# A change to a kernel

A Trainium2 kernel in raw Bass. Each change is traced through the code before it is run; then its result is given, and at the end why.

## The inputs

From the reference program:

~~~python
D_MODEL = 1024
BATCH = 1
SEQ = 128
DEPTH = 1
DEC_BATCH = 1
DEC_SEQ = 512
PAST_LEN = 128
GRID_W = 64
N_HEADS = 8
QK_DIM = 64
V_DIM = 2 * QK_DIM
QK_COLS = N_HEADS * 2 * QK_DIM
V_COLS = N_HEADS * V_DIM
AXIS_DIM = QK_DIM // 2
ROPE_BASE = 10000.0
CONV_W = D_MODEL
CONV_K = 3
N_GROUPS = 4
EXPERTS_PER_GROUP = 4
N_EXPERTS = N_GROUPS * EXPERTS_PER_GROUP
TOP_K = 2
D_EXPERT = 512
Q_BLOCK = 128
IN_COLS = 3 * CONV_W + 2 * QK_COLS + V_COLS + 2 * D_MODEL
EPS = 1e-6
kernel_name = "hybrid_diffusion_conv_diffattn_hmoe_step"
_drawn_inputs = setup_inputs
def setup_inputs(seed: int = 0) -> dict:
    key = jax.random.key(seed)
    ks = jax.random.split(key, 32)
    f32 = jnp.float32
    def nrm(k, shape, scale=1.0):
        return jax.random.normal(k, shape, f32) * scale
    d = D_MODEL
    return {
        "x_prompt": nrm(ks[0], (BATCH, SEQ, d)),
        "x_sample": nrm(ks[1], (DEC_BATCH, DEC_SEQ, d)),
        "cache_k": nrm(ks[2], (DEC_BATCH, DEPTH, PAST_LEN, N_HEADS, 2, QK_DIM)),
        "cache_v": nrm(ks[3], (DEC_BATCH, DEPTH, PAST_LEN, N_HEADS, V_DIM)),
        "c": nrm(ks[4], (DEC_BATCH, d)),
        "c_ctx": nrm(ks[5], (d,)),
        "w_ada": nrm(ks[6], (DEPTH, d, 6 * d), d ** -0.5),
        "b_ada": nrm(ks[7], (DEPTH, 6 * d), 0.02),
        "norm1_g": 1.0 + nrm(ks[8], (DEPTH, d), 0.02),
        "w_in": nrm(ks[9], (DEPTH, d, IN_COLS), d ** -0.5),
        "conv_w": nrm(ks[10], (DEPTH, CONV_K, CONV_W), CONV_K ** -0.5),
        "w_conv_out": nrm(ks[11], (DEPTH, CONV_W, d), CONV_W ** -0.5),
        "q_norm_g": 1.0 + nrm(ks[12], (DEPTH, QK_DIM), 0.02),
        "k_norm_g": 1.0 + nrm(ks[13], (DEPTH, QK_DIM), 0.02),
        "lambda_q1": nrm(ks[14], (DEPTH, QK_DIM), 0.1),
        "lambda_k1": nrm(ks[15], (DEPTH, QK_DIM), 0.1),
        "lambda_q2": nrm(ks[16], (DEPTH, QK_DIM), 0.1),
        "lambda_k2": nrm(ks[17], (DEPTH, QK_DIM), 0.1),
        "subln_g": 1.0 + nrm(ks[18], (DEPTH, V_DIM), 0.02),
        "w_attn_out": nrm(ks[19], (DEPTH, V_COLS, d), V_COLS ** -0.5),
        "w_o": nrm(ks[20], (DEPTH, d, d), d ** -0.5),
        "norm2_g": 1.0 + nrm(ks[21], (DEPTH, d), 0.02),
        "w_grp": nrm(ks[22], (DEPTH, d, N_GROUPS), d ** -0.5),
        "b_grp": nrm(ks[23], (DEPTH, N_GROUPS), 0.01),
        "w_exp": nrm(ks[24], (DEPTH, d, N_EXPERTS), d ** -0.5),
        "b_exp": nrm(ks[25], (DEPTH, N_EXPERTS), 0.01),
        "w1": nrm(ks[26], (DEPTH, N_EXPERTS, d, D_EXPERT), d ** -0.5),
        "w3": nrm(ks[27], (DEPTH, N_EXPERTS, d, D_EXPERT), d ** -0.5),
        "w2": nrm(ks[28], (DEPTH, N_EXPERTS, D_EXPERT, d), D_EXPERT ** -0.5),
    }
def setup_inputs(seed=0):
    import zlib
    import numpy as np
    out = dict(_drawn_inputs(seed))
    spreads = {}
    factors = {'q_norm_g': 6.288,
     'k_norm_g': 2.826,
     'lambda_q1': 8.0,
     'lambda_q2': 4.457,
     'lambda_k2': 3.253,
     'subln_g': 13.319,
     'b_grp': 15.51,
     'b_exp': 14.283,
     'cache_k': 8.0,
     'cache_v': 8.0,
     'norm2_g': 3.943}
    for name, (base, spread) in spreads.items():
        noise = np.random.default_rng([zlib.crc32(name.encode()), seed]).standard_normal(out[name].shape)
        drawn = base * np.exp(spread * noise) if base else spread * noise
        out[name] = __import__('jax').numpy.asarray(drawn.astype(out[name].dtype))
    for name, factor in factors.items():
        out[name] = (out[name] * factor).astype(out[name].dtype)
    return out
~~~

## The kernel

This version passes the check below. Parts that the changes do not touch are left out, as marked.

~~~python
import math
from contextlib import ExitStack
import numpy as np
import concourse.bass as bass
from concourse import mybir
P = 128
D = 1024
N_LAT = 512
N_CTX = 128
T = N_LAT + N_CTX
NT = T // P
CTX = NT - 1
KT = D // P
HEADS = 8
QK = 64
# ... lines 16 to 20 left out
EXPERTS = 16
EGROUPS = 4
FF = 512
SLOTS = 128
SLOT_BITS = 7
CHUNKS = T // SLOTS
CH = 4096
PAIR_ROWS = 1024
PAIRS_ALL = 2 * PAIR_ROWS
W_SLOTS = 4
# ... lines 31 to 41 left out
ROWS = sum(n for _, n in ROW.values())
# ... lines 43 to 86 left out
    last = NT - 1
# ... lines 88 to 99 left out
XG = 4
def last_use(name):
    kind, n = name
# ... lines 103 to 106 left out
    if kind in ("conv", "attn"):
        return INDEX[({"conv": "cv", "attn": "at"}[kind], 4 * n + 3)]
    what, part = divmod(n, 2)
# ... lines 110 to 114 left out
def build(nc, io):
    f32, i32, u32 = mybir.dt.float32, mybir.dt.int32, mybir.dt.uint32
    ALU, ACT, AX = mybir.AluOpType, mybir.ActivationFunctionType, mybir.AxisListType.X
    mult, add, sub = ALU.mult, ALU.add, ALU.subtract
    with ExitStack() as ctx:
        def sb(name, cols, dt=f32, rows=P):
            return ctx.enter_context(nc.sbuf_tensor(name, [rows, cols], dt))
        def sem(name):
            return ctx.enter_context(nc.semaphore(name))
        ring = sb("weight_ring", W_SLOTS * CH)
        x_sb = sb("x", NT * D)
        cols = sb("cols", COLS)
        rows = sb("rows", ROWS)
        mod = sb("mod", 96)
        rwts = sb("router_weights", KT * 20)
        ident = sb("ident", P)
        ones = sb("ones", P)
        tri = sb("tri", P)
        silu_c = sb("silu_c", 16)
# ... lines 134 to 140 stand in the diff
        ropeS = sb("ropeS", 2 * 4 * 64)
        eps = sb("eps", 1)
        neglam = sb("neglam", 8)
        qkstat = sb("qkstat", 2 * 16)
        sm = sb("softmax_stats", 4 * 8)
        ostat = sb("ostat", 2 * NT * HEADS)
# ... lines 147 to 153 stand in the diff
        meta = sb("expert_counts", 48, i32)
        arena = sb("arena", 10240 + 17408)
        Z = 10240
        def at(off, n, rows_=P):
            return arena[0:rows_, off:off + n]
        hT = at(0, KT * T).rearrange("p (k t) -> p k t", k=KT)
        o_tok = at(5120, NT * D).rearrange("p (i n) -> p i n", i=NT)
        qT = at(Z, 2560).rearrange("p (h t) -> p h t", h=GROUP_HEADS)
        kT = at(Z + 2560, 3072).rearrange("p (h t) -> p h t", h=GROUP_HEADS)
        v_sb = at(Z + 5632, 3072).rearrange("p (i n) -> p i n", i=NT + 1)
        prob = [at(Z + 8704 + 1280 * b, 1280).rearrange("p (c k) -> p c k", c=2) for b in range(2)]
        amix = [at(Z + 11264 + 640 * b, 640) for b in range(2)]
        aT = [at(Z + 12544 + 640 * b, 640) for b in range(2)]
        qk_n = [at(Z + 13824 + 512 * b, 512) for b in range(2)]
        qk_s = [at(Z + 14848 + 512 * b, 512) for b in range(2)]
        qk_r = [at(Z + 15872 + 512 * b, 512) for b in range(2)]
# ... lines 170 to 175 stand in the diff
        PADW = T + 4
        t_cc = [at(Z + 10240 + 640 * b, 640) for b in range(2)]
        t_m = [at(Z + 11520 + PADW * b, PADW) for b in range(2)]
        t_cv = [at(Z + 12808 + 642 * b, 642) for b in range(2)]
        gate1 = at(Z + 10240, 2048).rearrange("p (v n) -> p v n", v=2)
        t_gc = at(Z + 14336, 640)
        t_ga = at(Z + 14976, 640)
        t_at = at(Z + 15616, 640)
        t_wo = at(Z + 16256, 512)
        mod2 = at(0, 4096).rearrange("p (s v n) -> p s v n", s=2, v=2)
        h2 = at(Z + 5120, NT * D).rearrange("p (i n) -> p i n", i=NT)
# ... lines 187 to 192 left out
        e_less, e_exp = at(Z + 15392, NT), at(Z + 15397, NT)
        sums = at(Z + 15402, 2 * NT)
        logitT = [at(Z + 15424 + P * b, P, 20) for b in range(2)]
        counts, over, scan, scan2 = at(Z + 15680, 16), at(Z + 15696, 16), at(Z + 15712, 32), at(Z + 15744, 32)
        down = [at(5120, CH), at(Z + 10240, CH)]
        slot_hot = [at(4096 + 512 * b, 2 * SLOTS).rearrange("p (j s) -> p j s", j=2) for b in range(2)]
        pair_hot = [at(4352 + 512 * b, 2 * EXPERTS * CHUNKS).rearrange("p (j e) -> p j e", j=2) for b in range(2)]
        xg = [at(1024 * b, 1024) for b in range(XG)]
        xgT = at(4096, 1024).rearrange("p (k s) -> p k s", k=KT)
# ... lines 202 to 212 stand in the diff
        def col(name):
# ... lines 214 to 220 stand in the diff
            return w[:, 512 * n:512 * (n + 1)].rearrange("(k p) n -> p k n", p=P)
        def up_src(w, e):
            return w[e].rearrange("(k p) n -> p k n", p=P)
        def down_src(e):
            return io["w2"][e].rearrange("(k p) n -> p k n", p=P)
        s_cols, s_rows, s_rope, s_rwts = sem("cols_loaded"), sem("rows_loaded"), sem("rope_loaded"), sem("router_loaded")
        s_x = sem("x_loaded")
        s_kc = [sem(f"cached_k_loaded{g}") for g in range(GROUPS)]
        s_vc = [sem(f"cached_v_loaded{g}") for g in range(GROUPS)]
        s_w = [sem(f"weights_loaded{s}") for s in range(W_SLOTS)]
        s_job = sem("psum_job_done")
        s_emptied = {"dve": sem("emptied_by_dve"), "act": sem("emptied_by_act")}
        s_pool, s_dve, s_act = sem("pool_steps"), sem("dve_steps"), sem("act_steps")
        s_const = sem("constants_made")
        s_silu, s_siluc = sem("silu_act"), sem("silu_c_made")
        s_mod1 = sem("mod1_ready")
        s_xss, s_xsd, s_xrs, s_xn = sem("x_squares"), sem("x_sqrt"), sem("x_rstd"), sem("xn_ready")
        s_lamx, s_lame = sem("lam_sums"), sem("lam_exp")
        s_ropek = sem("rope_tables")
        s_sq, s_ss, s_sd, s_zn, s_m1, s_zr = (sem(n) for n in ("qk_squares", "qk_sums", "qk_sqrt", "qk_normed", "qk_cos_part", "qk_roped"))
        s_nk, s_nv = sem("new_k_stored"), sem("new_v_stored")
        s_tail = sem("first_scores_tail")
        s_scores, s_max, s_exp, s_mix = sem("scores"), sem("maxes"), sem("exps"), sem("mixed_probs")
        s_aTp, s_aT, s_pv, s_o = sem("probs_transposed"), sem("probsT_copied"), sem("pv_done"), sem("o_copied")
        s_oss, s_osd, s_on = sem("o_squares"), sem("o_sqrt"), sem("o_normed")
        s_rowpack, s_rowsT, s_rowsout = sem("rowpack_ready"), sem("rowsT_copied"), sem("rows_stored")
        s_g1rows, s_m2rows, s_g2rows = sem("gate1_rows"), sem("mod2_rows"), sem("gate2_rows")
        s_uT, s_ccp = sem("conv_ready"), sem("cc_ready")
        s_gc, s_ga, s_mixT = sem("gate_conv"), sem("gate_attn"), sem("merged")
        s_x2 = sem("x2_ready")
        s_x2ss, s_x2sum, s_x2sd, s_h2, s_h2out = sem("x2_squares"), sem("x2_sums"), sem("x2_sqrt"), sem("h2_ready"), sem("h2_stored")
        s_rpart = sem("router_bias_parts")
        s_rexp_in, s_rexp, s_mask, s_hot = sem("route_exp_in"), sem("route_exp"), sem("masks_ready"), sem("one_hots_ready")
        s_ramp, s_table, s_pairs, s_meta = sem("ramp_made"), sem("table_summed"), sem("slot_pairs_ready"), sem("meta_ready")
        s_slot = sem("slot_tokens_ready")
# ... lines 256 to 268 stand in the diff
            eng.wait_ge(s_emptied[who], count)
        def job_done(eng, kind, n):
            eng.wait_ge(s_job, INDEX[(kind, n)] + 1)
        def job_psum(kind, n):
            return pair[INDEX[(kind, n)] % PAIRS]
        def more_chunks(eng, body):
            eng.wait_ge(s_meta, 1)
            total = eng.value_load(meta[0:1, 32:33], min_val=0, max_val=EXPERTS * CHUNKS)
# ... lines 277 to 284 left out
        def _(sp):
            sp.dma_start(cols[:, :], io["cols"]).then_inc(s_cols, 16)
            sp.dma_start(rows[:, :], io["rows"].to_broadcast([P, ROWS])).then_inc(s_rows, 16)
# ... lines 288 to 292 left out
            sp.dma_start(x_sb[:, 0:4 * D].rearrange("p (i n) -> p i n", i=4), io["x_sample"].rearrange("(i p) n -> p i n", p=P)).then_inc(s_x, 16)
            sp.dma_start(x_sb[:, 4 * D:], io["x_prompt"]).then_inc(s_x, 16)
            for n in range(1, 4):
                load_chunk(n)
            sp.dma_start(ropet, io["rope"]).then_inc(s_rope, 16)
            sp.dma_start(rwts[:, :], io["w_route"]).then_inc(s_rwts, 16)
# ... lines 299 to 301 left out
            sp.dma_start(rows_dram, rowpackT[:, :]).then_inc(s_rowsout, 16)
            sp.wait_ge(s_rowsout, 16)
# ... lines 304 to 314 left out
                for v in range(2):
                    mod_row(mod2[:, s, v, :], 2 * (s + 1) + v).then_inc(s_m2rows, 16)
            def load_gate_up(e, b):
                for j, w in enumerate((io["w1"], io["w3"])):
                    sp.dma_start(gu_slot[2 * b + j].rearrange("p (k n) -> p k n", k=KT), up_src(w, e)).then_inc(s_wgu[b], 16)
# ... lines 320 to 328 stand in the diff
            load_down(0, 0)
            emptied(sp, INDEX[("wo", 2 * NT - 1)])
            load_down(1, 1)
            sp.wait_ge(s_h2out, 16 * NT)
            for v in range(2):
                mod_row(gate2[:, v, :], 6 + v).then_inc(s_g2rows, 16)
            with sp.Fori(0, (EXPERTS - 2) // 2) as it:
# ... lines 336 to 363 stand in the diff
        def _(pool):
            steps = [0]
            def link(ins):
                steps[0] += 1
                ins.then_inc(s_pool, 1)
                pool.wait_ge(s_pool, steps[0])
            nc.gpsimd.memset(ones[:, :], 1.0).then_inc(s_const, 1)
            link(nc.gpsimd.memset(ident[:, :], 0.0))
            nc.gpsimd.affine_select(out=ident[:, :], in_=ident[:, :], compare_op=ALU.not_equal, fill=1.0, base=0,
                                    pattern=[[-1, P]], channel_multiplier=1).then_inc(s_const, 1)
            link(nc.gpsimd.memset(tri[:, :], 0.0))
            nc.gpsimd.affine_select(out=tri[:, :], in_=tri[:, :], compare_op=ALU.is_ge, fill=1.0, base=0,
                                    pattern=[[-1, P]], channel_multiplier=1).then_inc(s_const, 1)
            nc.gpsimd.iota(ramp[:, :], pattern=[[1, P]], base=0, channel_multiplier=0).then_inc(s_ramp, 1)
            for z in range(2 * NT * GROUPS):
                g, zz = divmod(z, 2 * NT)
                which, i = divmod(zz, NT)
                b = z % 2
                if zz == 0:
                    if g:
                        emptied(pool, INDEX[("kcT", g - 1)])
                        pool.wait_ge(s_pv, 20 * g)
                    pool.dma_start(kc, io["cache_k"][:, GW * g:GW * (g + 1)]).then_inc(s_kc[g], 16)
                    pool.dma_start(v_sb[:, 4, :], io["cache_v"][:, GW * g:GW * (g + 1)]).then_inc(s_vc[g], 16)
# ... lines 388 to 392 left out
                if i == CTX:
# ... lines 394 to 396 left out
                    if which == 1:
                        pool.wait_ge(s_zr, z + 1)
                        pool.dma_start(io["new_k"][:, GW * g:GW * (g + 1)], qk_r[b]).then_inc(s_nk, 16)
                    continue
                src = qk_n[b].rearrange("p (s x a f) -> p s x a f", s=8, x=2, a=2)
                dst = qk_r[b].rearrange("p (s x a f) -> p s x a f", s=8, x=2, a=2)
                sin = ropeS[:, 256 * which + 64 * i:256 * which + 64 * (i + 1)].rearrange("p (x a f) -> p x a f", x=2, a=2)
                nc.gpsimd.tensor_tensor(dst[:, :, :, 0, :], src[:, :, :, 1, :], sin[:, :, 0, :].unsqueeze(1).to_broadcast([P, 8, 2, 16]), mult)
                link(nc.gpsimd.tensor_tensor(dst[:, :, :, 1, :], src[:, :, :, 0, :], sin[:, :, 1, :].unsqueeze(1).to_broadcast([P, 8, 2, 16]), mult))
                pool.wait_ge(s_m1, z + 1 - (z // 5))
# ... lines 407 to 441 stand in the diff
        def _(act):
            A = nc.scalar.activation
            def evict(kind, n, out, in_, func=ACT.Copy):
                job_done(act, kind, n)
                return A(out, in_, func).then_inc(s_emptied["act"], 1)
# ... lines 447 to 451 left out
            A(silu_c[:, :], col("cT"), ACT.Silu).then_inc(s_siluc, 1)
            act.wait_ge(s_x, 32)
            for i in range(NT):
                A(xn[:, i, :], x_sb[:, D * i:D * (i + 1)], ACT.Square, accum_out=stat[:, i:i + 1]).then_inc(s_xss, 1)
            act.wait_ge(s_xss, NT)
            act.wait_ge(s_const, 4)
            A(stat[:, NT:2 * NT], stat[:, 0:NT], ACT.Sqrt, bias=eps[:, :], scale=1.0 / D).then_inc(s_xsd, 1)
            act.wait_ge(s_xrs, 1)
            for i in range(NT):
                A(xn[:, i, :], x_sb[:, D * i:D * (i + 1)], ACT.Copy, scale=stat[:, 2 * NT + i:2 * NT + i + 1]).then_inc(s_xn, 1)
# ... lines 462 to 471 left out
            A(neglam[:, 2:4], neglam[:, 0:2], ACT.Exp).then_inc(s_lame, 1)
            def qk_stats(z):
# ... lines 474 to 477 left out
                A(qk_s[b], job_psum("qk", z)[:, 0:512], ACT.Square).then_inc(s_sq, 1)
                act.wait_ge(s_ss, z + 1)
                A(qkstat[:, 16 * b + 8:16 * b + 16], qkstat[:, 16 * b:16 * b + 8], ACT.Sqrt, bias=eps[:, :], scale=1.0 / QK).then_inc(s_sd, 1)
            def qkT_copy(z):
# ... lines 482 to 484 left out
                if which == 0:
                    dst = qT[:, :, P * i:P * (i + 1)]
                else:
                    off = P * i if i < CTX else KEYS
                    dst = kT[:, :, off:off + P]
                evict("qkT", z, dst, src)
            for g in range(GROUPS):
# ... lines 492 to 508 left out
                act.dma_start(io["new_v"][:, GW * g:GW * (g + 1)], v_sb[:, 5, :]).then_inc(s_nv, 16)
                def probs_T(n):
# ... lines 511 to 515 left out
                    A(aT[n % 2][:, 0:w], psum[:, 3072:3072 + w], ACT.Copy).then_inc(s_aT, 1)
# ... lines 517 to 533 left out
            evict("rowsT", 0, rowpackT[:, :], job_psum("rowsT", 0)[0:64, 0:P])
            act.wait_ge(s_emptied["act"], EMPTIED[INDEX[("rowsT", 0)]][1])
            act.sem_inc(s_rowsT, 1)
            act.wait_ge(s_oss, 1)
            A(ostat[:, 40:80], ostat[:, 0:40], ACT.Sqrt, bias=eps[:, :], scale=1.0 / P).then_inc(s_osd, 1)
            for n in range(KT):
                if n >= 2:
# ... lines 541 to 546 stand in the diff
                A(oT[:, 4 * half:4 * half + 4, P * i:P * (i + 1)], job_psum("oT", j)[:, 0:512].rearrange("p (h t) -> p h t", h=4),
                  ACT.Copy, scale=rowpack[:, 0:1]).then_inc(s_emptied["act"], 1)
            for n in range(KT):
                if n >= 1:
                    emptied(act, INDEX[("cv", n - 1)])
                evict("gc", n, t_gc, job_psum("gc", n)[:, 0:T], ACT.Sigmoid)
# ... lines 553 to 555 left out
            for j in range(2 * NT):
                i, half = divmod(j, 2)
                act.wait_ge(s_x2, j + 1)
                A(h2[:, i, 512 * half:512 * (half + 1)], x_sb[:, D * i + 512 * half:D * i + 512 * (half + 1)], ACT.Square,
                  accum_out=stat[:, j:j + 1]).then_inc(s_x2ss, 1)
                evict("x2T", j, x2T[:, i, 4 * half:4 * half + 4, :], job_psum("x2T", j)[:, 0:512].rearrange("p (k t) -> p k t", k=4))
                if half:
                    act.wait_ge(s_x2sum, i + 1)
                    A(stat[:, 3 * NT + i:3 * NT + i + 1], stat[:, 2 * NT + i:2 * NT + i + 1], ACT.Sqrt, bias=eps[:, :],
                      scale=1.0 / D).then_inc(s_x2sd, 1)
                    evict("logitT", i, logitT[i % 2], job_psum("logitT", i)[0:20, 0:P])
            act.wait_ge(s_h2, NT)
            act.dma_start(h2_dram[P * CTX:P * NT, :], h2[:, CTX, :]).then_inc(s_h2out, 16)
# ... lines 569 to 574 stand in the diff
            def gate(k):
                act.wait_ge(s_gu, k + 1)
                A(sg, psum[:, 1024:1536], ACT.Silu).then_inc(s_sg, 1)
# ... lines 578 to 615 stand in the diff
            V = nc.vector
            steps = [0]
            def link(ins):
                steps[0] += 1
                ins.then_inc(s_dve, 1)
                dve.wait_ge(s_dve, steps[0])
            V.memset(eps[:, :], EPS).then_inc(s_const, 1)
            dve.wait_ge(s_xsd, 1)
            V.reciprocal(stat[:, 2 * NT:3 * NT], stat[:, NT:2 * NT]).then_inc(s_xrs, 1)
            def ada_copy(n):
                job_done(dve, "adaT", n)
                V.tensor_tensor(mod[:, 8 * n:8 * n + 8].rearrange("p (n v) -> p n v", v=2),
                                job_psum("adaT", n)[:, 0:8].rearrange("p (n v) -> p n v", v=2),
                                col("b_ada")[:, 4 * n:4 * n + 4].unsqueeze(2).to_broadcast([P, 4, 2]), add).then_inc(s_emptied["dve"], 1)
# ... lines 630 to 632 left out
            V.scalar_tensor_tensor(out=a1[:, :].rearrange("p (k v) -> p k v", v=2), in0=mod[:, 16:32].rearrange("p (k v) -> p k v", v=2),
                                   scalar=1.0, in1=col("g1").unsqueeze(2).to_broadcast([P, KT, 2]), op0=add, op1=mult).then_inc(s_mod1, 1)
# ... lines 635 to 644 left out
            V.reduce_sum(neglam[:, 0:2], qk_s[0][:, 0:128].rearrange("p (a n) -> p a n", a=2), axis=AX).then_inc(s_lamx, 1)
# ... lines 646 to 662 left out
            def qk_norm(z):
# ... lines 664 to 668 left out
                V.reduce_sum(ss, qk_s[b].rearrange("p (s d) -> p s d", d=QK), axis=AX).then_inc(s_ss, 1)
# ... lines 670 to 683 left out
            for g in range(GROUPS):
# ... lines 685 to 693 left out
                def mix(n):
# ... lines 695 to 702 left out
                    V.scalar_tensor_tensor(out=amix[n % 2][:, 0:w], in0=prob[n % 2][:, 1, 0:w], scalar=st[:, 2:3],
                                           in1=prob[n % 2][:, 0, 0:w], op0=mult, op1=add).then_inc(s_mix, 1)
                for m in range(items + 3):
# ... lines 706 to 708 left out
                    if m < items:
# ... lines 710 to 715 left out
                        V.reduce_max(st[:, 0:2], S2, axis=AX, negate=True).then_inc(s_max, 1)
# ... lines 717 to 734 left out
            V.tensor_tensor(r_bias.rearrange("p (v n) -> p v n", v=2), job_psum("rbias", 0)[:, 0:40].rearrange("p (v n) -> p v n", v=2),
                            row("b_route").unsqueeze(1).to_broadcast([P, 2, 20]), add).then_inc(s_emptied["dve"], 1)
# ... lines 737 to 760 left out
            for n in range(KT):
# ... lines 762 to 766 left out
                V.tensor_tensor(t_m[b][:, N_LAT + 3:T + 3], ps[:, N_LAT:T], t_cc[b][:, N_LAT:T], mult).then_inc(s_emptied["dve"], 1)
# ... lines 768 to 774 left out
                V.tensor_tensor(uT[:, n, N_LAT:T], ps[:, N_LAT:T], t_cv[b][:, N_LAT + 2:T + 2], mult).then_inc(s_emptied["dve"], 1)
            for n in range(KT):
                emptied(dve, INDEX[("gc", n)])
                job_done(dve, "cv", n)
                V.tensor_tensor(mixT[:, n, :], job_psum("cv", n)[:, 0:T], t_gc, mult).then_inc(s_emptied["dve"], 1)
# ... lines 780 to 783 left out
                V.tensor_tensor(t_at, job_psum("at", n)[:, 0:T], t_ga, mult).then_inc(s_emptied["dve"], 1)
                emptied(dve, INDEX[("at", n)])
                V.tensor_tensor(mixT[:, n, :], mixT[:, n, :], t_at, add).then_inc(s_mixT, 1)
# ... lines 787 to 791 left out
            def residual(j):
                i, n = divmod(j, 2)
                if j:
                    dve.wait_ge(s_x2, j)
# ... lines 796 to 799 left out
                xs = x_sb[:, D * i + 512 * n:D * i + 512 * (n + 1)]
                V.tensor_tensor(xs, xs, t_wo, add).then_inc(s_x2, 1)
            def rstd(i):
                return stat[:, 4 * NT + i:4 * NT + i + 1]
            def x2_rstd(i):
                dve.wait_ge(s_x2ss, 2 * i + 2)
                V.tensor_tensor(stat[:, 2 * NT + i:2 * NT + i + 1], stat[:, 2 * i:2 * i + 1], stat[:, 2 * i + 1:2 * i + 2],
                                add).then_inc(s_x2sum, 1)
# ... lines 808 to 813 left out
            def h2_shifted(i):
                V.tensor_tensor(h2[:, i, :], h2[:, i, :], mod2[:, 1, int(i == CTX), :], add).then_inc(s_h2, 1)
# ... lines 816 to 825 left out
            def choose(i):
# ... lines 827 to 832 left out
                V.scalar_tensor_tensor(out=logit, in0=job_psum("route", i)[:, 0:20], scalar=rstd(i), in1=r_bias[:, 20 * v:20 * (v + 1)],
                                       op0=mult, op1=add).then_inc(s_emptied["dve"], 1)
# ... lines 835 to 848 left out
                V.tensor_tensor(tile_both(i), tile_masks(i)[:, 0, :], tile_masks(i)[:, 1, :], add).then_inc(s_mask, 1)
# ... lines 850 to 893 left out
            choose(NT - 1)
            h2_shifted(NT - 1)
            places(NT - 1)
            dve.wait_ge(s_table, NT)
# ... lines 898 to 909 stand in the diff
            link(V.tensor_scalar(over, counts, float(SLOTS), None, ALU.is_gt))
            for c in range(2, CHUNKS):
                link(V.scalar_tensor_tensor(out=over, in0=counts, scalar=float(SLOTS * c), in1=over, op0=ALU.is_gt, op1=add))
            V.memset(scan, 0.0)
            link(V.memset(scan2, 0.0))
            link(V.tensor_copy(scan[:, 16:32], over))
            a, b_ = scan, scan2
            for d in (1, 2, 4, 8):
                link(V.tensor_tensor(b_[:, 16:32], a[:, 16:32], a[:, 16 - d:32 - d], add))
                a, b_ = b_, a
# ... lines 920 to 961 stand in the diff
            def open_job(kind, n):
                j = INDEX[(kind, n)]
                if j >= PAIRS:
                    emptied(pe, j - PAIRS)
# ... lines 966 to 970 left out
            pe.wait_ge(s_const, 4)
# ... lines 972 to 1078 left out
            mm(ps[:, 0:40], ones[:, :], r_part, start=True, stop=True).then_inc(s_job, 1)
# ... lines 1080 to 1089 left out
            for j in range(2 * NT):
                i, half = divmod(j, 2)
# ... lines 1092 to 1110 left out
            def x2_T(j):
                i, half = divmod(j, 2)
                ps = open_job("x2T", j)
                pe.wait_ge(s_x2, j + 1)
# ... lines 1115 to 1165 left out
            mm(ps[:, 0:16], ones[:, :], rt[NT - 1][:, 48:64], start=True, stop=True).then_inc(s_job, 1)
            emptied(pe, INDEX[("count", 0)])
            def tokens_T(k, gathered, value, b):
                pe.wait_ge(gathered, value)
                for t in range(KT):
                    last = tr(psum[:, P * t:P * (t + 1)], xg[b][:, P * t:P * (t + 1)], ident[:, :])
                last.then_inc(s_T, 1)
            def gate_up(k, loaded, value, b):
                pe.wait_ge(s_xgT, k + 1)
                pe.wait_ge(loaded, value)
                for j in range(2):
                    w = gu_slot[2 * b + j].rearrange("p (k n) -> p k n", k=KT)
                    for t in range(KT):
                        last = mm(psum[:, 1024 + 512 * j:1536 + 512 * j], xgT[:, t, :], w[:, t, :], start=(t == 0), stop=(t == KT - 1))
                last.then_inc(s_gu, 1)
            def hidden_T(k):
                pe.wait_ge(s_hh, k + 1)
                for t in range(4):
                    last = tr(psum[:, 2048 + P * t:2048 + P * (t + 1)], hh[:, P * t:P * (t + 1)], ident[:, :])
                last.then_inc(s_HT, 1)
# ... lines 1186 to 1193 stand in the diff
                for half in range(2):
# ... lines 1195 to 1201 stand in the diff
            hidden_T(0)
            gate_up(1, s_wgu[1], 32, 1)
            tokens_T(2, s_xg[2], 16, 2)
            down_proj(0, s_wd[0], 16, 0, first=True)
            hidden_T(1)
            gate_up(2, s_wgu[0], 64, 0)
            tokens_T(3, s_xg[3], 16, 3)
            down_proj(1, s_wd[1], 16, 1)
            hidden_T(2)
            with pe.Fori(0, 3) as it:
                for j in range(4):
                    e, b = 4 * it + 3 + j, (1 + j) % 2
                    gate_up(e, s_wgu[b], it * 64 + 32 * ((3 + j) // 2 + 1), b)
                    tokens_T(e + 1, s_xg[j], it * 16 + 32, j)
                    down_proj(e - 1, s_wd[1 - b], it * 32 + 16 * ((2 + j) // 2 + 1), 1 - b)
                    hidden_T(e)
            gate_up(15, s_wgu[1], 32 * 8, 1)
            down_proj(14, s_wd[0], 16 * 8, 0)
# ... lines 1220 to 1226 stand in the diff
            more_chunks(pe, more)
def rope_tables():
    grid_w, axis = 64, QK // 2
    tok = np.arange(N_LAT)
    pos = np.stack([tok // grid_w, tok % grid_w], axis=1).astype(np.float32)
    inv = (1.0 / (np.float32(10000.0) ** (np.arange(0, axis, 2, dtype=np.float32) / np.float32(axis)))).astype(np.float32)
# ... lines 1233 to 1236 left out
def kernel(**inputs):
# ... lines 1238 to 1248 left out
    rows = np.concatenate([x["q_norm_g"][0], x["k_norm_g"][0], x["lambda_q1"][0], x["lambda_k1"][0], x["lambda_q2"][0], x["lambda_k2"][0],
# ... lines 1250 to 1257 left out
    f32, u32 = mybir.dt.float32, mybir.dt.uint32
    io = {name: nc.dram_tensor("in_" + name, a.shape, f32, kind="ExternalInput").ap() for name, a in arrays.items()}
    outs = {"y_prompt": (N_CTX, D), "y_sample": (N_LAT, D), "new_k": (P, D), "new_v": (P, D)}
    for name, shape in outs.items():
        io[name] = nc.dram_tensor(name, shape, f32, kind="ExternalOutput").ap()
    for name, shape, dt in (("rows_scratch", (64, P), f32), ("h2_scratch", (T, D), f32), ("y_scratch", (PAIRS_ALL, D), f32),
                            ("table_scratch", (SLOTS, EXPERTS * CHUNKS), u32)):
        io[name] = nc.dram_tensor(name, shape, dt, kind="Internal").ap()
# ... lines 1266 to 1269 left out
~~~

## The check

Each version is built for the chip and then run in the instruction-level simulator with its race detector on. The run must end, and the outputs must be finite and agree with the reference within bounds. A version can fail by a data race, a semaphore race, a deadlock, NaN or inf, wrong values, a read of memory that it has not written, or a refusal by the build. The simulator fills memory that was never written with NaN and refuses most reads of bytes that still belong to an earlier tile.

## Change 1, to the kernel above

~~~diff
--- before.py
+++ after.py
@@ -134,7 +134,6 @@
         ada_rows = [sb(f"ada_rows{b}", 512, rows=2) for b in range(2)]
         a1 = sb("scale1_g", 16)
         rowpack = sb("rowpack", 64)
-        rowpackT = sb("rowpackT", P, rows=64)
         stat = sb("stat", 5 * NT)
         chunk_of = sb("chunk_of", 2 * NT, u32)
         ropeC = sb("ropeC", 2 * 4 * 64)
@@ -147,7 +146,12 @@
         ramp = sb("ramp", P, u32)
         idx = sb("slot_tokens", EXPERTS * CHUNKS, u32)
         idxp = sb("slot_pairs", EXPERTS * CHUNKS, u32)
-        idxc = sb("slot_now", 2, u32)
+        idx_lat = ramp[:, 0:EXPERTS * CHUNKS]
+        idx_ctx = sb("slot_rows_ctx", EXPERTS * CHUNKS, u32)
+        is_ctx = ropeC[:, 0:EXPERTS * CHUNKS]
+        w_slot = ropeC[:, 128:128 + EXPERTS + 1]
+        ctx_now = ropeC[:, 160:161]
+        idxc = sb("slot_now", 4, u32)
         unused = sb("unused", 3)
         comb = sb("pair_weights", 2 * NT)
         pair_vals = sb("pair_values", 2 * NT)
@@ -170,6 +174,7 @@
         kc = at(Z + 16896, 512)
         ropet = at(Z + 8704, 512)
         xn = at(5120, NT * D).rearrange("p (i n) -> p i n", i=NT)
+        rowpackT = at(Z, P, 64)
         oT = at(Z, KT * T).rearrange("p (k t) -> p k t", k=KT)
         uT = at(Z + 5120, KT * T).rearrange("p (k t) -> p k t", k=KT)
         mixT = at(5120, KT * T).rearrange("p (k t) -> p k t", k=KT)
@@ -202,11 +207,11 @@
         sg = at(Z, 512)
         hh = at(Z + 512, 512)
         hhT = at(Z + 1024, 512).rearrange("p (k s) -> p k s", k=4)
-        ys = [at(Z + 1536 + 1024 * b, 1024) for b in range(2)]
+        acc = [at(Z + 1536 + 1024 * b, 1024) for b in range(2)]
+        gated = at(Z + 7168, 1024)
         gate2 = at(Z + 5120, 2048).rearrange("p (v n) -> p v n", v=2)
         slot = [ring[:, CH * s:CH * (s + 1)] for s in range(W_SLOTS)]
         gu_slot = [slot[2], slot[3], slot[0], slot[1]]
-        yg = [ring[:, 1024 * j:1024 * (j + 1)] for j in range(2 * NT)]
         psum = ctx.enter_context(nc.psum_tensor("psum", [P, 4096], f32))
         pair = [psum[:, 1024 * j:1024 * (j + 1)] for j in range(PAIRS)]
         table_psum = pair[PAIRS - 1][:, 512:512 + EXPERTS * CHUNKS]
@@ -214,7 +219,8 @@
             return cols[:, COL[name][0]:COL[name][0] + COL[name][1]]
         def row(name):
             return rows[:, ROW[name][0]:ROW[name][0] + ROW[name][1]]
-        rows_dram, h2_dram, y_dram = io["rows_scratch"], io["h2_scratch"], io["y_scratch"]
+        rows_dram, h2_dram = io["rows_scratch"], io["h2_scratch"]
+        w_dram = nc.dram_tensor("w_scratch", (PAIRS_ALL, 1), f32, kind="Internal").ap()
         def chunk_src(name):
             kind, n = name
             w = {"ada": io["w_ada"], "in": io["w_in"], "conv": io["w_conv_out"], "attn": io["w_attn_out"], "o": io["w_o"]}[kind]
@@ -256,13 +262,14 @@
         s_xg = [sem(f"tokens_gathered{b}") for b in range(XG)]
         s_T, s_xgT, s_gu, s_sg, s_hh, s_HT, s_hhT, s_d = (sem(n) for n in (
             "xg_transposed", "xgT_copied", "gate_up_done", "silu_done", "hidden_ready", "hidden_transposed", "hiddenT_copied", "down_done"))
-        s_ydve, s_yact = sem("y_left_copied"), sem("y_right_copied")
+        s_gate, s_prod, s_y = sem("slot_gates_ready"), sem("y_gated"), sem("rows_added")
+        s_comb, s_wout, s_rows_of = sem("pair_weights_ready"), sem("pair_weights_stored"), sem("slot_rows_ready")
+        s_ws = [sem(f"slot_weights_gathered{b}") for b in range(XG)]
+        s_acc, s_put = sem("rows_gathered"), sem("rows_put_back")
         s_wgu = [sem(f"gate_up_loaded{b}") for b in range(2)]
         s_wd = [sem(f"down_loaded{b}") for b in range(2)]
-        s_yst = [sem(f"y_stored{b}") for b in range(2)]
-        s_ofx, s_ofw, s_ofy, s_ofst = sem("more_tokens_gathered"), sem("more_weights_loaded"), sem("more_y_stored"), sem("more_y_confirmed")
-        s_yg = [sem(f"y_gathered{i}") for i in range(NT)]
-        s_out, s_outx = sem("out_ready"), sem("out_stored")
+        s_ofx, s_ofw, s_ofy, s_ofst = sem("more_tokens_gathered"), sem("more_weights_loaded"), sem("more_rows_put"), sem("more_rows_confirmed")
+        s_outx = sem("x2_stored")
         block = ctx.enter_context(nc.Block())
         def emptied(eng, j):
             who, count = EMPTIED[j]
@@ -320,9 +327,13 @@
             def load_down(e, b):
                 sp.dma_start(down[b].rearrange("p (k n) -> p k n", k=4), down_src(e)).then_inc(s_wd[b], 16)
             load_gate_up(0, 0)
-            for i in range(NT - 1):
-                sp.wait_ge(s_h2, i + 1)
-                sp.dma_start(h2_dram[P * i:P * (i + 1), :], h2[:, i, :]).then_inc(s_h2out, 16)
+            for i in range(NT):
+                sp.wait_ge(s_x2, 2 * i + 2)
+                dst = io["y_prompt"] if i == CTX else io["y_sample"][P * i:P * (i + 1), :]
+                sp.dma_start(dst, x_sb[:, D * i:D * (i + 1)]).then_inc(s_outx, 16)
+                if i < CTX:
+                    sp.wait_ge(s_h2, i + 1)
+                    sp.dma_start(h2_dram[P * i:P * (i + 1), :], h2[:, i, :]).then_inc(s_h2out, 16)
             job_done(sp, "wo", 2 * NT - 1)
             load_gate_up(1, 1)
             sp.wait_ge(s_xg[0], 16)
@@ -336,28 +347,20 @@
                 for b in range(2):
                     sp.wait_ge(s_gu, 2 * it + b + 1)
                     load_gate_up(2 * it + b + 2, b)
-                    sp.wait_ge(s_d, 2 * it + b + 1)
+                    sp.wait_ge(s_d, 4 * it + 2 * b + 2)
                     load_down(2 * it + b + 2, b)
             def more(e, c, k):
-                sp.wait_ge(s_d, k + EXPERTS)
+                sp.wait_ge(s_d, k * 2 + 2 * EXPERTS)
                 for j, w in enumerate((io["w1"], io["w3"])):
                     sp.dma_start(gu_slot[j].rearrange("p (k n) -> p k n", k=KT), up_src(w, e)).then_inc(s_ofw, 16)
                 sp.dma_start(down[0].rearrange("p (k n) -> p k n", k=4), down_src(e)).then_inc(s_ofw, 16)
             more_chunks(sp, more)
             job = sp.value_load(meta[0:1, 32:33], min_val=0, max_val=EXPERTS * CHUNKS)
-            for b in range(2):
-                sp.wait_ge(s_yst[b], 16 * EXPERTS // 2)
+            sp.wait_ge(s_outx, 16 * NT)
+            sp.wait_ge(s_put, 32 * EXPERTS)
             with sp.If(job > 0):
                 sp.wait_ge(s_ofst, job)
                 sp.sem_inc(s_ofst, 1)
-            for i in range(NT):
-                for j in range(2):
-                    sp.dma_start(yg[2 * i + j], y_dram[PAIR_ROWS * j + P * i:PAIR_ROWS * j + P * (i + 1), :]).then_inc(s_yg[i], 16)
-            for i in range(NT):
-                sp.wait_ge(s_out, i + 1)
-                dst = io["y_prompt"] if i == CTX else io["y_sample"][P * i:P * (i + 1), :]
-                sp.dma_start(dst, x_sb[:, D * i:D * (i + 1)]).then_inc(s_outx, 16)
-            sp.wait_ge(s_outx, 16 * NT)
             sp.wait_ge(s_nk, 16 * GROUPS)
             sp.wait_ge(s_nv, 16 * GROUPS)
         @block.gpsimd
@@ -407,35 +410,59 @@
                 nc.gpsimd.tensor_tensor(qk_r[b], qk_r[b], qk_s[b], add).then_inc(s_zr, 1)
             def gather(b, index, signal):
                 nc.gpsimd.indirect_dma_start(xg[b], None, h2_dram, bass.IndirectOffsetOnAxis(ap=index, axis=0)).then_inc(signal, 16)
-            def scatter(b, index, signal):
-                nc.gpsimd.indirect_dma_start(y_dram, bass.IndirectOffsetOnAxis(ap=index, axis=0), ys[b], None,
+            def gather_weight(column, index, signal):
+                nc.gpsimd.indirect_dma_start(w_slot[:, column:column + 1], None, w_dram, bass.IndirectOffsetOnAxis(ap=index, axis=0),
                                              bounds_check=PAIRS_ALL - 1, oob_is_err=False).then_inc(signal, 16)
+            def take_rows(b, lat, ctx_, signal):
+                nc.gpsimd.indirect_dma_start(acc[b], None, io["y_sample"], bass.IndirectOffsetOnAxis(ap=lat, axis=0),
+                                             bounds_check=N_LAT - 1, oob_is_err=False).then_inc(signal, 16)
+                nc.gpsimd.indirect_dma_start(acc[b], None, io["y_prompt"], bass.IndirectOffsetOnAxis(ap=ctx_, axis=0),
+                                             bounds_check=N_CTX - 1, oob_is_err=False).then_inc(signal, 16)
+            def put_rows(b, lat, ctx_, signal):
+                nc.gpsimd.indirect_dma_start(io["y_sample"], bass.IndirectOffsetOnAxis(ap=lat, axis=0), acc[b], None,
+                                             bounds_check=N_LAT - 1, oob_is_err=False).then_inc(signal, 16)
+                nc.gpsimd.indirect_dma_start(io["y_prompt"], bass.IndirectOffsetOnAxis(ap=ctx_, axis=0), acc[b], None,
+                                             bounds_check=N_CTX - 1, oob_is_err=False).then_inc(signal, 16)
             pool.wait_ge(s_slot, 1)
             pool.wait_ge(s_h2out, 16 * NT)
             for e in range(XG):
                 gather(e, idx[:, e * CHUNKS:e * CHUNKS + 1], s_xg[e])
+            pool.wait_ge(s_wout, 32)
+            for e in range(XG):
+                gather_weight(e, idxp[:, e * CHUNKS:e * CHUNKS + 1], s_ws[e])
+            pool.wait_ge(s_rows_of, 1)
+            pool.wait_ge(s_outx, 16 * NT)
             for e in range(EXPERTS):
+                lat, ctx_ = idx_lat[:, e * CHUNKS:e * CHUNKS + 1], idx_ctx[:, e * CHUNKS:e * CHUNKS + 1]
+                if e:
+                    pool.wait_ge(s_put, 32 * e)
+                take_rows(e % 2, lat, ctx_, s_acc)
                 if e + XG < EXPERTS:
                     pool.wait_ge(s_T, e + 1)
                     gather(e % XG, idx[:, (e + XG) * CHUNKS:(e + XG) * CHUNKS + 1], s_xg[e % XG])
-                pool.wait_ge(s_ydve, e + 1)
-                pool.wait_ge(s_yact, e + 1)
-                scatter(e % 2, idxp[:, e * CHUNKS:e * CHUNKS + 1], s_yst[e % 2])
+                pool.wait_ge(s_y, e + 1)
+                put_rows(e % 2, lat, ctx_, s_put)
+                if e + XG < EXPERTS:
+                    gather_weight(e + XG, idxp[:, (e + XG) * CHUNKS:(e + XG) * CHUNKS + 1], s_ws[e % XG])
             copies = steps[0]
             def more(e, c, k):
                 pool.wait_ge(s_T, k + EXPERTS)
-                pool.wait_ge(s_yst[1], 16 * EXPERTS // 2)
-                nc.gpsimd.tensor_copy(idxc[:, 0:1], idx[:, bass.ds(e * CHUNKS + c, 1)])
-                nc.gpsimd.tensor_copy(idxc[:, 1:2], idxp[:, bass.ds(e * CHUNKS + c, 1)]).then_inc(s_pool, 1)
+                pool.wait_ge(s_put, 32 * EXPERTS)
+                now = bass.ds(e * CHUNKS + c, 1)
+                nc.gpsimd.tensor_copy(idxc[:, 0:1], idx[:, now])
+                nc.gpsimd.tensor_copy(idxc[:, 1:2], idxp[:, now])
+                nc.gpsimd.tensor_copy(idxc[:, 2:3], idx_lat[:, now])
+                nc.gpsimd.tensor_copy(idxc[:, 3:4], idx_ctx[:, now])
+                nc.gpsimd.tensor_copy(ctx_now[:, 0:1], is_ctx[:, now]).then_inc(s_pool, 1)
                 pool.wait_ge(s_pool, k + (copies + 1))
                 nc.gpsimd.tensor_tensor(unused[:, 0:1], ones[:, 0:1], ones[:, 0:1], mult)
                 gather(0, idxc[:, 0:1], s_ofx)
-                pool.wait_ge(s_ydve, k + EXPERTS + 1)
+                gather_weight(EXPERTS, idxc[:, 1:2], s_ofx)
+                take_rows(0, idxc[:, 2:3], idxc[:, 3:4], s_ofx)
+                pool.wait_ge(s_y, k + EXPERTS + 1)
                 nc.gpsimd.tensor_tensor(unused[:, 1:2], ones[:, 0:1], ones[:, 0:1], mult)
-                pool.wait_ge(s_yact, k + EXPERTS + 1)
-                nc.gpsimd.tensor_tensor(unused[:, 2:3], ones[:, 0:1], ones[:, 0:1], mult)
-                scatter(0, idxc[:, 1:2], s_ofy)
-                pool.wait_ge(s_ofy, k * 16 + 16)
+                put_rows(0, idxc[:, 2:3], idxc[:, 3:4], s_ofy)
+                pool.wait_ge(s_ofy, k * 32 + 32)
                 pool.sem_inc(s_ofst, 1)
             more_chunks(pool, more)
         @block.scalar
@@ -541,6 +568,7 @@
                     job_done(act, "cb", n - 2)
                     emptied(act, INDEX[("cx", n - 2)])
                 evict("cc", n, t_cc[n % 2], job_psum("cc", n)[:, 0:T])
+            act.wait_ge(s_rowsout, 16)
             for j in range(2 * NT):
                 i, half = divmod(j, 2)
                 job_done(act, "oT", j)
@@ -569,6 +597,10 @@
             act.wait_ge(s_rexp_in, 1)
             A(g_exp, g_less, ACT.Exp)
             A(e_exp, e_less, ACT.Exp).then_inc(s_rexp, 1)
+            act.wait_ge(s_comb, 1)
+            for j in range(2):
+                act.dma_start(w_dram[PAIR_ROWS * j:PAIR_ROWS * j + T, :].rearrange("(i p) o -> p (i o)", p=P),
+                              comb[:, NT * j:NT * (j + 1)], allow_slow_non_contiguous=True).then_inc(s_wout, 16)
             def tokens_T(k):
                 act.wait_ge(s_T, k + 1)
                 A(xgT.rearrange("p k s -> p (k s)"), psum[:, 0:1024], ACT.Copy).then_inc(s_xgT, 1)
@@ -578,38 +610,20 @@
             def hidden_T(k):
                 act.wait_ge(s_HT, k + 1)
                 A(hhT.rearrange("p k s -> p (k s)"), psum[:, 2048:2560], ACT.Copy).then_inc(s_hhT, 1)
-            def y_right(k, b):
-                act.wait_ge(s_d, k + 1)
-                A(ys[b][:, 512:1024], psum[:, 3072:3584], ACT.Copy).then_inc(s_yact, 1)
             tokens_T(0)
             gate(0)
             tokens_T(1)
             hidden_T(0)
-            for e in (1, 2):
+            with act.Fori(1, EXPERTS - 1) as e:
                 gate(e)
                 tokens_T(e + 1)
-                y_right(e - 1, (e - 1) % 2)
                 hidden_T(e)
-            with act.Fori(0, 6) as it:
-                for j in range(2):
-                    e = 2 * it + 3 + j
-                    gate(e)
-                    tokens_T(e + 1)
-                    act.wait_ge(s_yst[j], it * 16 + 16)
-                    y_right(e - 1, j)
-                    hidden_T(e)
-            gate(15)
-            act.wait_ge(s_yst[0], 16 * 7)
-            y_right(14, 0)
-            hidden_T(15)
-            act.wait_ge(s_yst[1], 16 * 7)
-            y_right(15, 1)
-            act.wait_ge(s_yst[0], 16 * 8)
+            gate(EXPERTS - 1)
+            hidden_T(EXPERTS - 1)
             def more(e, c, k):
                 tokens_T(k + EXPERTS)
                 gate(k + EXPERTS)
                 hidden_T(k + EXPERTS)
-                y_right(k + EXPERTS, 0)
             more_chunks(act, more)
         @block.vector
         def _(dve):
@@ -898,12 +912,16 @@
             V.tensor_scalar(idxp[:, :], table_psum, float(PAIRS_ALL), None, add).then_inc(s_pairs, 1)
             dve.wait_ge(s_pairs, 1)
             V.tensor_scalar(idx[:, :], idxp[:, :], PAIR_ROWS - 1, None, ALU.bitwise_and).then_inc(s_slot, 1)
+            link(V.tensor_scalar(idx_lat[:, :], idxp[:, :], PAIRS_ALL + PAIR_ROWS - 1, None, ALU.bitwise_and))
+            V.tensor_scalar(idx_ctx[:, :], idx_lat[:, :], N_LAT, None, ALU.bitwise_xor)
+            dve.wait_ge(s_slot, 1)
+            V.tensor_scalar(is_ctx[:, :], idx[:, :], float(N_LAT), None, ALU.is_ge).then_inc(s_rows_of, 1)
             dve.wait_ge(s_rexp, 1)
             gsum, whole = sums[:, 0:NT], sums[:, NT:2 * NT]
             link(V.reduce_sum(gsum, g_exp.rearrange("p (i n) -> p i n", i=NT), axis=AX))
             link(V.scalar_tensor_tensor(out=whole, in0=e_exp, scalar=1.0, in1=gsum, op0=add, op1=mult))
             link(V.reciprocal(comb[:, 0:NT], whole))
-            link(V.tensor_tensor(comb[:, NT:2 * NT], comb[:, 0:NT], e_exp, mult))
+            V.tensor_tensor(comb[:, NT:2 * NT], comb[:, 0:NT], e_exp, mult).then_inc(s_comb, 1)
             job_done(dve, "count", 0)
             V.tensor_copy(counts, job_psum("count", 0)[:, 0:16]).then_inc(s_emptied["dve"], 1)
             emptied(dve, INDEX[("count", 0)])
@@ -920,42 +938,42 @@
             link(V.tensor_copy(meta[:, 0:16], counts))
             link(V.tensor_copy(meta[:, 16:32], a[:, 15:31]))
             V.tensor_copy(meta[:, 32:33], a[:, 31:32]).then_inc(s_meta, 1)
-            def hidden(k):
+            dve.wait_ge(s_g2rows, 32)
+            link(V.tensor_tensor(gate2[:, 1, :], gate2[:, 1, :], gate2[:, 0, :], sub))
+            dve.wait_ge(s_rows_of, 1)
+            def hidden(k, column):
                 dve.wait_ge(s_sg, k + 1)
-                V.tensor_tensor(hh, psum[:, 1536:2048], sg, mult).then_inc(s_hh, 1)
-            def y_left(k, b):
-                dve.wait_ge(s_d, k + 1)
-                V.tensor_copy(ys[b][:, 0:512], psum[:, 2560:3072]).then_inc(s_ydve, 1)
-            hidden(0)
-            for e in (1, 2):
-                hidden(e)
-                y_left(e - 1, (e - 1) % 2)
-            with dve.Fori(0, 6) as it:
-                for j in range(2):
-                    e = 2 * it + 3 + j
-                    hidden(e)
-                    dve.wait_ge(s_yst[j], it * 16 + 16)
-                    y_left(e - 1, j)
-            hidden(15)
-            dve.wait_ge(s_yst[0], 16 * 7)
-            y_left(14, 0)
-            dve.wait_ge(s_yst[1], 16 * 7)
-            y_left(15, 1)
-            dve.wait_ge(s_yst[0], 16 * 8)
+                V.scalar_tensor_tensor(out=hh, in0=psum[:, 1536:2048], scalar=w_slot[:, column:column + 1], in1=sg,
+                                       op0=mult, op1=mult).then_inc(s_hh, 1)
+            def slot_gates(flag):
+                V.scalar_tensor_tensor(out=gated, in0=gate2[:, 1, :], scalar=flag, in1=gate2[:, 0, :], op0=mult,
+                                       op1=add).then_inc(s_gate, 1)
+            def add_rows(k, b):
+                dve.wait_ge(s_gate, k + 1)
+                for half in range(2):
+                    dve.wait_ge(s_d, k * 2 + (half + 1))
+                    part = gated[:, 512 * half:512 * (half + 1)]
+                    V.tensor_tensor(part, psum[:, 2560 + 512 * half:3072 + 512 * half], part, mult).then_inc(s_prod, 1)
+                    dve.wait_ge(s_prod, k * 2 + (half + 1))
+                    rows_ = acc[b][:, 512 * half:512 * (half + 1)]
+                    last = V.tensor_tensor(rows_, rows_, part, add)
+                last.then_inc(s_y, 1)
+            for e in range(EXPERTS):
+                dve.wait_ge(s_ws[e % XG], 16 * (e // XG + 1))
+                hidden(e, e)
+                if e:
+                    dve.wait_ge(s_acc, 32 * e)
+                    add_rows(e - 1, (e - 1) % 2)
+                    dve.wait_ge(s_y, e)
+                slot_gates(is_ctx[:, e * CHUNKS:e * CHUNKS + 1])
+            dve.wait_ge(s_acc, 32 * EXPERTS)
+            add_rows(EXPERTS - 1, (EXPERTS - 1) % 2)
             def more(e, c, k):
-                hidden(k + EXPERTS)
-                y_left(k + EXPERTS, 0)
+                hidden(k + EXPERTS, EXPERTS)
+                dve.wait_ge(s_y, k + EXPERTS)
+                slot_gates(ctx_now[:, 0:1])
+                add_rows(k + EXPERTS, 0)
             more_chunks(dve, more)
-            dve.wait_ge(s_g2rows, 32)
-            for i in range(NT):
-                v = int(i == CTX)
-                dve.wait_ge(s_yg[i], 32)
-                y1, y2 = yg[2 * i], yg[2 * i + 1]
-                link(V.tensor_scalar(y1, y1, comb[:, i:i + 1], None, mult))
-                link(V.scalar_tensor_tensor(out=y1, in0=y2, scalar=comb[:, NT + i:NT + i + 1], in1=y1, op0=mult, op1=add))
-                link(V.tensor_tensor(y1, y1, gate2[:, v, :], mult))
-                xs = x_sb[:, D * i:D * (i + 1)]
-                V.tensor_tensor(xs, xs, y1, add).then_inc(s_out, 1)
         @block.tensor
         def _(pe):
             mm, tr = nc.tensor.matmul, nc.tensor.transpose
@@ -1186,8 +1204,7 @@
             def down_proj(k, loaded, value, b, first=False):
                 pe.wait_ge(s_hhT, k + 1)
                 if not first:
-                    pe.wait_ge(s_ydve, k)
-                    pe.wait_ge(s_yact, k)
+                    pe.wait_ge(s_prod, k * 2)
                 if loaded is not None:
                     pe.wait_ge(loaded, value)
                 w = down[b].rearrange("p (k n) -> p k n", k=4)
@@ -1195,7 +1212,7 @@
                     for t in range(4):
                         last = mm(psum[:, 2560 + 512 * half:3072 + 512 * half], hhT[:, t, :], w[:, t, 512 * half:512 * (half + 1)],
                                   start=(t == 0), stop=(t == 3))
-                last.then_inc(s_d, 1)
+                    last.then_inc(s_d, 1)
             tokens_T(0, s_xg[0], 16, 0)
             gate_up(0, s_wgu[0], 32, 0)
             tokens_T(1, s_xg[1], 16, 1)
@@ -1220,7 +1237,7 @@
             hidden_T(15)
             down_proj(15, s_wd[1], 16 * 8, 1)
             def more(e, c, k):
-                tokens_T(k + EXPERTS, s_ofx, (k + 1) * 16, 0)
+                tokens_T(k + EXPERTS, s_ofx, (k + 1) * 64, 0)
                 gate_up(k + EXPERTS, s_ofw, (k + 1) * 48, 0)
                 hidden_T(k + EXPERTS)
                 down_proj(k + EXPERTS, None, 0, 0)
~~~

### Trace

1. The hunks in order.
   - `rowpackT` moves from its own tensor to `at(Z, P, 64)`.
   - `idx_lat` aliases `ramp[:, 0:80]`. `is_ctx`, `w_slot` and `ctx_now` alias `ropeC` columns 0:80, 128:145 and 160. `idx_ctx` is new and `idxc` grows to 4.
   - `ys` becomes `acc` over the same bytes. `gated` takes Z+7168..8192 and `yg` goes.
   - `w_dram` replaces `y_dram`, and semaphores are swapped.
   - SP stores x2 to the outputs early, counts `s_d` in twos and drops the final combine.
   - Pool gains `gather_weight`, `take_rows` and `put_rows`.
   - ACT waits for `s_rowsout`, stores `comb` and loses `y_right`.
   - DVE derives indices, folds the weight into `hh`, and gates and adds rows.
   - PE waits on `s_prod` and increments `s_d` per half. The overflow wait becomes 64.

2. Space: `rowpackT` frees 512 bytes per partition; `idx_ctx` and `idxc` add 328. Semaphores rise by two: 12 added, 10 removed.

3. `rowpackT` at Z..Z+128 overlays `qT`. Can PE still be reading `qT`? ACT evicts it after its group loop, whose last `aT` copies depend on finished scores. The next writer is `oT` on ACT, now behind `act.wait_ge(s_rowsout, 16)`, so the store has finished reading. Could that wait close a cycle? `s_rowsT` is raised before it on ACT. The SP lines just before the rows store are left out, so no cycle is visible or excluded there.

4. Index arithmetic. A filled slot has `idxp` = 1024·j + token; an empty one 2048.
   - `& 3071` gives the token, or 2048. Bound 511 passes only latent tokens.
   - `^ 512` sends 512..639 to 0..127, 0..511 to 512..1023 and 2048 to 2560. Bound 127 passes only context tokens.
   - `idx` of an empty slot is 0, so `is_ctx` is 0 there.

   `link` covers `idx_lat` before `idx_ctx`, and `wait_ge(s_slot, 1)` covers `idx`. `idx_ctx` carries no increment, but the following `is_ctx` on DVE's strict FIFO raises `s_rows_of`, so its completion follows. The printed overwrite of `ramp` comes after `s_table`; its readers build the one-hots, in lines left out.

5. `ropeC` aliases are f32. Columns 0:80, 128:145 and 160 are disjoint within 512. DVE writes the first after the rope work. Pool's weight gathers follow `s_wout`, hence `s_comb`, hence those same DVE steps. Empty slots are skipped by the bound 2047 and keep the old contents. Their products never reach DRAM, because both scatters skip 2048 and 2560. Old `ropeC` values are finite rope values.

6. `w_dram`: two stores fill rows 0..639 and 1024..1663, with `(i p) o -> p (i o)` matching `comb[:, NT*j:...]`. Pool waits for the full 32. Rows 640..1023 are never indexed. `comb`'s last write lost `link`, but `s_comb` guards its only remaining reader.

7. Early x2 stores: SP waits `s_x2 >= 2*i + 2`, both halves of tile i. The printed code writes `x_sb` no more after `residual`. For i = 4 SP waits 10, which needs the last `wo`, whose weights were loaded before. Pool waits `s_outx, 80` before the first `take_rows`.

8. `acc`, Z+1536..3584, lies in the old `oT` range, read by PE long before `s_table`. Every partition there was written, so rows skipped by both gathers hold finite old data. `gated` lies in `h2`; DVE waits `s_g2rows, 32`, which SP starts only after `s_h2out, 80`.

9. `take_rows` puts two DMAs into the same `acc[b]` with no wait between. Is this a write-write race? DMAs on one queue are not ordered, as the Trainium skill says on its DMA page. The rows written are disjoint, however: step 4 shows that each partition passes at most one bound. Consumers need both, 32 per expert. A detector that charged the whole destination to each DMA would object; a precise one has no shared byte. The earlier code had scatters e and e+1 into `y_dram` in flight together, which weakly suggests actual rows are followed. This remains a risk.

10. Read-add-write on the outputs. At e = 0: take, `s_y >= 1`, put. At e = 1: `s_put >= 32` before the take. At e = 15: `s_put >= 480`. A token routed to two experts therefore sees the first sum. Put(e) reads `acc` only after `s_y >= e+1`. DVE meets `s_acc >= 32*e` before it can raise `s_y` to e, and take(e) comes later, so no foreign increment fills that wait.

11. Weights: expert 0 waits `s_ws[0] >= 16`, 4 waits 32, 15 waits `s_ws[3] >= 64`. Gather e+4 is issued after `s_y >= e+1`, past DVE's earlier wait. Progress: `s_y = e+1` needs expert e+1's hidden and weight, issued at trip e-3, and PE's tokens e+2, issued at trip e-2. No circle.

12. DVE: `gated` is rewritten only after `wait_ge(s_y, e)`. In `add_rows`, half 0 waits `s_d >= 2k+1` and reads bank 5 while PE fills bank 6; half 1 waits 2k+2. `s_prod` guards the product before the add. PE's next `down_proj(k)` waits `s_prod >= 2k`, both products of k-1. Each instruction has one PSUM tensor input.

13. Removing `y_right` removed ACT's `s_d` wait before `hhT` is rewritten. Is PE still reading `hhT`? ACT's `hidden_T(e)` waits `s_HT >= e+1`; PE issues `down_proj(e-1)` before `hidden_T(e)`. Matmuls complete in program order, as the Trainium skill's TensorE page states. This closes it, e = 15 included. `sg` is safe because `s_gu(e)` follows PE's `s_hh >= e`. `hh` is safe because `gate_up(e)` follows `hidden_T(e-1)`. ACT's loop 1..14 gives gates 0..15 and tokens 0..15.

14. SP reload: `s_d >= 4*it + 2*b + 2` means that `down_proj(2it+b)` is complete; at it = 6, b = 1 the value is 28, expert 13.

15. Overflow trip k = 0: Pool waits `s_put >= 512`, makes five copies, waits on `s_pool`, then issues four DMAs on `s_ofx`. PE waits 64, so DVE's reads of `w_slot` column 16 and `acc[0]` follow through `s_gu`, `s_sg`. `s_gate >= 17`, `s_d >= 33, 34` and `s_prod >= 32` match the sixteen main trips. `s_ofy >= 32k+32` closes the trip before `idxc` or `ctx_now` is rewritten. SP waits `s_d >= 32 + 2k` before reloading. The end waits cover `s_put`, `s_ofst` and `s_outx`.

16. Values: weighting `hh` by the pair weight commutes with the down projection. `gate2[1]-gate2[0]`, times the flag, plus `gate2[0]`, selects the row. x2 plus both experts' parts is the former sum.

17. No certain fault was found. The riskiest access is the pair of unordered gathers into one `acc[b]`, closed by the disjoint bounds on `idx_lat` and `idx_ctx`; the unseen SP lines before the rows store come second. The forecast is a pass, with a race report as the leading alternative.

Verdict before the run: it passes the check (chance of passing: 80 in 100).

### Result

The version failed with a data race.

~~~text
RaceCondition: Single-core race (core 0)
WRITE(arena) without proper synchronization with prior op WRITE(arena) that updates rows_gathered to 16, but this WRITE only waited on rows_gathered >= 0. Both are SDMA packets (numbered per (queue, engine) ring, over the whole run, in the order their producers registered them): prior is packets on SWDGE queue 0 (qPoolDynamic) engines 0,1,2,3,4,5,6,7,8,9,10,11,12,13,14,15 (#14 on engine 0); current is packets on SWDGE queue 0 (qPoolDynamic) engines 0,1,2,3,4,5,6,7,8,9,10,11,12,13,14,15 (#15 on engine 0): same ring (engine 0), but no packet from #14 up to (not including) #15 carries DMB or WB,  [cut]
Prior Instruction I-477 :  PL DMACopy out=[dt.float32@arena_set+11776:[[27648, 128], [1, 1024]]] in=[dt.float32@y_sample_set:[[1024, 512], [1, 1024]], dt.uint32@ramp_set:[[128, 128], [1, 1]], R[Pool_val_511_475]] queue=qPoolDynamic mode=Copy oob_is_err=False cce_op=AluOpType.bypass single_packet=False ant_dge_precooked=False  update:S[rows_gathered]+=16
Current Instruction I-480 :  PL DMACopy out=[dt.float32@arena_set+11776:[[27648, 128], [1, 1024]]] in=[dt.float32@y_prompt_set:[[1024, 128], [1, 1024]], dt.uint32@slot_rows_ctx_set:[[80, 128], [1, 1]], R[Pool_val_127_478]] queue=qPoolDynamic mode=Copy oob_is_err=False cce_op=AluOpType.bypass single_packet=False ant_dge_precooked=False  update:S[rows_gathered]+=16
~~~

## Trying a fix

Step 9 named this pair: I-477, the `y_sample` gather, and I-480, the `y_prompt` gather, both write `acc[0]` at `arena` + 11776, and I-480 waited only for `rows_gathered >= 0`. Disjoint bounds give no ordering; the check charges the whole destination. The overflow pair on `s_ofx` has the same slip.

~~~diff
--- before.py
+++ after.py
@@ -414,7 +414,10 @@
                 nc.gpsimd.indirect_dma_start(w_slot[:, column:column + 1], None, w_dram, bass.IndirectOffsetOnAxis(ap=index, axis=0),
                                              bounds_check=PAIRS_ALL - 1, oob_is_err=False).then_inc(signal, 16)
-            def take_rows(b, lat, ctx_, signal):
+            def take_rows(b, lat, ctx_, signal, landed):
                 nc.gpsimd.indirect_dma_start(acc[b], None, io["y_sample"], bass.IndirectOffsetOnAxis(ap=lat, axis=0),
                                              bounds_check=N_LAT - 1, oob_is_err=False).then_inc(signal, 16)
+                pool.wait_ge(signal, landed)
+                if signal is s_ofx:
+                    nc.gpsimd.tensor_tensor(unused[:, 2:3], ones[:, 0:1], ones[:, 0:1], mult)
                 nc.gpsimd.indirect_dma_start(acc[b], None, io["y_prompt"], bass.IndirectOffsetOnAxis(ap=ctx_, axis=0),
                                              bounds_check=N_CTX - 1, oob_is_err=False).then_inc(signal, 16)
@@ -437,5 +440,5 @@
                 if e:
                     pool.wait_ge(s_put, 32 * e)
-                take_rows(e % 2, lat, ctx_, s_acc)
+                take_rows(e % 2, lat, ctx_, s_acc, 32 * e + 16)
                 if e + XG < EXPERTS:
                     pool.wait_ge(s_T, e + 1)
@@ -459,5 +462,5 @@
                 gather(0, idxc[:, 0:1], s_ofx)
                 gather_weight(EXPERTS, idxc[:, 1:2], s_ofx)
-                take_rows(0, idxc[:, 2:3], idxc[:, 3:4], s_ofx)
+                take_rows(0, idxc[:, 2:3], idxc[:, 3:4], s_ofx, k * 64 + 48)
                 pool.wait_ge(s_y, k + EXPERTS + 1)
                 nc.gpsimd.tensor_tensor(unused[:, 1:2], ones[:, 0:1], ones[:, 0:1], mult)
~~~

For expert e the second gather starts only after `s_acc` holds all 32e + 16 increments issued so far; in overflow trip k it starts after 64k + 48, which covers tokens, weights and latent rows. Neither wait depends on a consumer, so no cycle arises, and final counts stay 32 and 64. The spare column of `unused` keeps the overflow wait in the form of its neighbours. The main risk is a second fault hidden behind this early race. Chance of passing: 80 in 100.

The patched version passed the check.

The run confirms that ordering the two gathers ends the race report; it was not run on a chip. If a skipped row is left unwritten, the row bounds already keep the bytes apart, and the patch then only adds order that the check asks for. No run showed that the added `tensor_tensor` into `unused[:, 2:3]` is needed. `put_rows` needs no such wait: its two scatters write different tensors.

## Why change 1 failed

The Trainium skill's DMA page decides the case: one queue does not order a later DMA's write after an earlier DMA's write, and a wait on the first DMA's completion semaphore before the second is issued does. Before the change, ACT and DVE wrote disjoint halves of `ys[b]`, and no DMA did.

On a chip the bytes should be disjoint: `idx_lat` below 512 and `idx_ctx` below 128 cannot both hold for one slot. If skipped rows were written, ordering would not help, since the second DMA would overwrite the first. So likely only the checker objects.

The trace in hindsight. Step 9 went wrong. It found the exact pair and asked the right question, then closed it with "a precise one has no shared byte", assuming that the detector would leave out rows that `bounds_check` skips.

Its support was two earlier scatters in flight into `y_dram`. That is a different form: in a scatter the index selects destination rows, while in `take_rows` it selects source rows, and `acc[b], None` is a plain destination with no offset. The passing scatters therefore say nothing about two gathers into one tile.

The printed code showed two writes of the same access pattern, no wait between them, and both increments on one semaphore whose printed waits ask only for the full count of both (`32 * e`, or 64 per overflow trip). Step 17 called this the riskiest access and still forecast a pass at 80, which the unsupported assumption did not justify. The recounted space, semaphore and overflow numbers in steps 2, 14 and 15 hold, and the patched version keeps those final counts.

To carry over. When two DMAs write overlapping access patterns, as two bounds-checked gathers into one SBUF tile do, look for a wait on the first one's full increment before the second is issued, even on one queue. Disjoint indices on the source side do not make the destinations disjoint for the race check.
